# A change to a kernel

A Trainium2 kernel in raw Bass. Each change is traced through the code before it is run; then its result is given, and at the end why.

## The inputs

From the reference program:

~~~python
D_MODEL = 1024
BATCH = 1
SEQ = 512
DEPTH = 2
DEC_BATCH = 8
DEC_SEQ = 1
PAST_LEN = 4096
PAGE_SIZE = 128
N_MIXERS = 2
N_MLA_LAYERS = (DEPTH + 1) // 2
N_DIL_LAYERS = DEPTH // 2
MLA_HEADS = 16
MLA_NOPE = 64
MLA_ROPE = 32
MLA_VDIM = 64
MLA_Q_LORA = 384
MLA_KV_LORA = 256
ROPE_THETA = 10000.0
MLA_BLOCK_Q = 128
DIL_GROUPS = ((128, 1), (512, 4), (2048, 16))
DIL_HEADS = 8
DIL_HEAD_DIM = 64
D_FF = 4 * D_MODEL
EPS = 1e-6
NEG_INF = -1e30
kernel_name = "mla_dilated_swa_hybrid_step"
~~~

The reference program's inputs, by name, type and shape:

~~~text
x_prompt: float32 [1, 512, 1024]
x_sample: float32 [8, 1, 1024]
cache_mla_ckv: float32 [1, 320, 128, 256]
cache_mla_kpe: float32 [1, 320, 128, 32]
page_table: int32 [8, 32]
state_dil_kv_w128: float32 [1, 8, 128, 2, 8, 64]
state_dil_kv_w512: float32 [1, 8, 512, 2, 8, 64]
state_dil_kv_w2048: float32 [1, 8, 2048, 2, 8, 64]
mla_w_dq: float32 [1, 1024, 384]
mla_g_q: float32 [1, 384]
mla_w_uq: float32 [1, 384, 1536]
mla_w_dkv: float32 [1, 1024, 288]
mla_g_kv: float32 [1, 256]
mla_w_uk: float32 [1, 256, 16, 64]
mla_w_uv: float32 [1, 256, 16, 64]
mla_w_o: float32 [1, 1024, 1024]
dil_w_qkv: float32 [1, 1024, 4608]
dil_w_o: float32 [1, 512, 1024]
norm_mix: float32 [2, 1024]
norm_ffn: float32 [2, 1024]
ffn_w_up: float32 [2, 1024, 4096]
ffn_w_down: float32 [2, 4096, 1024]
norm_final: float32 [1024]
~~~

## The kernel

This version passes the check below. Parts that the changes do not touch are left out, as marked.

~~~python
from contextlib import ExitStack
import numpy as np
import concourse.bass as bass
from concourse import mybir
F32 = mybir.dt.float32
F32R = mybir.dt.float32r
I32 = mybir.dt.int32
ALU = mybir.AluOpType
ACT = mybir.ActivationFunctionType
AX = mybir.AxisListType.X
P = 128
NS = 8
NP = 512
T = NS + NP
HALF = T // 2
D = 1024
DT = D // P
FF = 4096
EPS = 1e-6
H, NOPE, ROPE, VD = 16, 64, 32, 64
QL, KVL = 384, 256
MLA_SCALE = float((NOPE + ROPE) ** -0.5)
PAST, PAGE = 4096, 128
GH, E = 8, 64
GROUPS = ((128, 1), (512, 4), (2048, 16))
DIL_SCALE = float(E ** -0.5)
KC = 8
MC = 256
WC = KC * MC
NB_T = NP // P
KPP = 8
NG = PAST // (P * KPP)
# ... lines 33 to 36 left out
NEG = -1e30
# ... lines 38 to 40 left out
    def at(self, name, back=0):
        base = self.n.get(name, 0) - back
        if self.i is not None and self.per.get(name):
            return self.i * self.per[name] + base
        return base
    def tick(self, name, k=1):
        self.n[name] = self.n.get(name, 0) + k
        return self.at(name)
# ... lines 49 to 58 left out
def program(nc, io):
    with ExitStack() as ctx:
        def sb(name, shape, dt=F32, at=None):
            return (at or ctx).enter_context(nc.sbuf_tensor(name, shape, dt))
        xT = sb("xT", [P, DT, T])
        tmp = sb("tmp", [P, 4, T])
        rstd = sb("rstd", [P, T])
# ... lines 66 to 70 left out
        whl = sb("whl", [P, 2, 2, WC], F32R)
        ident = sb("ident", [P, P])
        ones = sb("ones", [P, P])
        gains = sb("gains", [P, 5 * DT + 5])
        rope = sb("rope", [P, T])
        causal = sb("causal", [P, P])
        dist = sb("dist", [P, 1152])
        sdist = sb("sdist", [P, 3 * GH])
        half = sb("half", [P, 2, P])
        heads = sb("heads", [P, P])
        sq = sb("sq", [P, 2, T])
        mxs = sb("mxs", [P, 4])
        nbs = sb("nbs", [P, 4])
        den = sb("den", [P, 4])
        rden = sb("rden", [P, 4])
        idx = sb("idx", [P, NS * NG], I32)
        pti = sb("pti", [NS * NG, 8], I32)
        ptf = sb("ptf", [NS * NG, 8], F32)
        ptT = sb("ptT", [8, NS * NG], F32)
        sel = sb("sel", [8, P], F32)
        poff = sb("poff", [P, 1], F32)
        ctxH = ExitStack()
        hA = sb("hA", [P, DT, 2, T], F32R, ctxH)
# ... lines 94 to 101 left out
        xin = sb("xin", [P, NB_T, D], F32, cx)
        xsin = sb("xsin", [NS, D], F32, cx)
        cx.close()
        cm = ExitStack()
        ckvT = sb("ckvT", [P, 2, T], F32, cm)
# ... lines 107 to 113 left out
        cq = sb("cq", [P, 3, T], F32, cx)
# ... lines 115 to 119 left out
        onat = sb("onat", [P, NB_T, H * VD], F32, cx2)
        qh = sb("qh", [96, 4, T], F32, cx2)
# ... lines 122 to 160 left out
        total = sb("total", [P, 2, NB_T, GH], F32, cx)
# ... lines 162 to 168 left out
        ps = ctx.enter_context(nc.psum_tensor("ps", [P, 8, 512], F32))
# ... lines 170 to 172 left out
        qrep = sq[:].rearrange("p a n -> p (a n)")[:, 0:8 * P].rearrange("p (j h b) -> p j h b", j=8, h=H)
        prod = rstd[:, 0:3 * P].rearrange("p (k n) -> p k n", k=3)
        latent = rstd[:, 0:KVL]
        flat = tmp[:].rearrange("p a n -> p (a n)")
        pexp = flat[:, 0:4 * KPP * 32]
        pturn = flat[:, 4 * KPP * 32:8 * KPP * 32]
        peak = rstd[0:GH, 0:NP]
# ... lines 180 to 185 stand in the diff
            return hA[:, k, hl, :]
        def h_ffn(k, hl):
            return (hB if k < EARLY else hA)[:, k, hl, :]
        keyS = [dv[:, 0, i, :] for i in range(4)]
        queryS = [dv[:, 1 + i, :, :] for i in range(2)]
        prodKS = [sq[:, i, 0:GH * E] for i in range(2)]
        valS = [dv[:, 2, i, :] for i in range(4)] + [vend[:, i, :] for i in range(2)] + prodKS
        unit = ps[:].rearrange("p (u a) n -> p u a n", a=2)
        def cols(t, f):
            sl = bass.ds(f, 1) if not isinstance(f, int) else slice(f, f + 1)
            return t[:, sl, :].rearrange("p f (a b) -> p f a b", a=2)
        def part(t, f, hl):
            sl = bass.ds(f, 1) if not isinstance(f, int) else slice(f, f + 1)
            return t[:, sl, hl, :]
# ... lines 200 to 206 stand in the diff
        chunk_low = semaphore("chunk_low")
        first_chunk_used = semaphore("first_chunk_used")
        tile_summed = semaphore("tile_summed")
        tile_taken = semaphore("tile_taken")
        tile_ready = semaphore("tile_ready")
        tile_high = semaphore("tile_high")
        tile_low = semaphore("tile_low")
        squares_ready = semaphore("squares_ready")
        squares_used = semaphore("squares_used")
        norm_squared = semaphore("norm_squared")
        squares_added = semaphore("squares_added")
# ... lines 218 to 220 left out
        root_ready = semaphore("root_ready")
        pages_ready = semaphore("pages_ready")
# ... lines 223 to 225 left out
        probs_ready = semaphore("probs_ready")
# ... lines 227 to 230 left out
        output_taken = semaphore("output_taken")
# ... lines 232 to 234 left out
        dil_exp = semaphore("dil_exp")
# ... lines 236 to 253 left out
        keys_exp = semaphore("keys_exp")
# ... lines 255 to 296 left out
        def due(count):
            return not isinstance(count, int) or count > 0
        def full(slot):
            return [(lambda hl: whl[:, slot, hl, :], wraw[:, slot, :])]
        def narrow(slot):
            return [(lambda hl: whl[:, slot, hl, 0:KC * P], wraw[:, slot, 0:KC * P])]
        def swapped(out, raw, rope0):
            hr = ROPE // 2
            return [(lambda hl: out(hl)[..., P - ROPE - raw.shape[-1]:P - ROPE], raw),
                    (lambda hl: out(hl)[..., P - ROPE:P - hr], raw[..., rope0 + hr:rope0 + ROPE]),
                    (lambda hl: out(hl)[..., P - hr:P], raw[..., rope0:rope0 + hr])]
        def rotary(slot):
            return swapped(lambda hl: whl[:, slot, hl, 0:KC * P].rearrange("p (k m) -> p k m", k=KC),
                           wraw[:, slot, 0:KC * ROPE].rearrange("p (k m) -> p k m", k=KC), 0)
        def pair(slot):
            nq = 3 * 2 * (NOPE + ROPE)
# ... lines 313 to 319 stand in the diff
        def dil_unit(k):
            return k // 2, k % 2
        def far(b):
            return slice(NS + b, T, NB_T)
        block = ctx.enter_context(nc.Block())
        @block.tensor
        def _(pe):
            vw = View()
            def z_begin(u=None, every=False):
                if every:
                    pe.wait_ge(tile_taken, vw.at("tile_summed"))
                else:
                    if due(vw.at("tile_summed", 3)):
                        pe.wait_ge(tile_taken, vw.at("tile_summed", 3))
                return vw.n.get("tile_summed", 0) % 4 if u is None else u
            def z_end(ins):
                ins.then_inc(tile_summed, 1)
                vw.tick("tile_summed")
# ... lines 338 to 364 left out
            def norm_sum(nt):
                u = z_begin()
                for f in range(nt):
                    n = vw.tick("squares_ready")
                    pe.wait_ge(squares_ready, n)
                    for a in range(2):
                        ins = pe.matmul(ps[:, 2 * u + a, 0:HALF], ones[:], sq[:, (n - 1) % 2, a * HALF:(a + 1) * HALF],
                                        start=(f == 0), stop=(f == nt - 1))
                    if f < nt - 1:
                        ins.then_inc(squares_used, 1)
                z_end(ins)
            def split_ready(n):
# ... lines 377 to 397 stand in the diff
                for m in range(2):
# ... lines 399 to 431 stand in the diff
                u = z_begin()
                tok = slice(NS + t * P, NS + (t + 1) * P)
                for a in range(2):
                    c = slice(a * 512, (a + 1) * 512)
                    for k in range(2):
                        pe.matmul(ps[:, 2 * u + a, :], ckvH[:, k, 0, tok], hi[:, k, c], start=(k == 0), stop=False)
# ... lines 438 to 443 stand in the diff
                n = tok.stop - tok.start
                for k in range(2):
                    pe.transpose(ps[0:n, 2 * u, k * P:(k + 1) * P], ckvT[:, k, tok], ident[:])
                z_end(pe.transpose(ps[0:n, 2 * u, KVL:KVL + ROPE], kpeT[64:96, tok], ident[64:96, 64:96]))
            mark["latents"] = vw.at("tile_summed")
            slot_ = [0]
# ... lines 450 to 471 left out
            def turn(i):
# ... lines 473 to 476 left out
                for b in range(t + 1):
                    ins = pe.transpose(ps[:, 2 + i % 2, b * P:(b + 1) * P], pr[:, i % 2, b * P:(b + 1) * P], ident[:])
                ins.then_inc(turned_ready, 1)
            def values(i):
                h, t = i // NB_T, i % NB_T
                pe.wait_ge(turned_taken, i + 1)
                if due(i - 1):
                    pe.wait_ge(output_taken, i - 1)
                for b in range(t + 1):
                    ins = pe.matmul(ps[:, 4 + i % 2, 0:VD], pT[:, i % 2, b * P:(b + 1) * P],
# ... lines 487 to 492 stand in the diff
                if i % 8 in PROJECT and i < NI - 8:
                    project(PROJECT.index(i % 8))
                if i % 8 == 0 and i < NI:
                    pe.wait_ge(tile_taken, vw.at("tile_summed"))
                if i < NI:
                    scores(i)
# ... lines 499 to 508 left out
            mark["onat"] = vw.at("tile_summed")
# ... lines 510 to 522 left out
            pe.wait_ge(tile_taken, vw.at("tile_summed"))
            def score_group(n):
# ... lines 525 to 534 left out
                pe.matmul(out, qbd[b % 2][:, 8, :], KT[:, n % KR, KPP * KVL:], start=False, stop=True).then_inc(keys_scored, 1)
# ... lines 536 to 546 left out
            def sum_rows(b):
                pe.wait_ge(rows_ready, b + 1)
                c = (b % 2) * 64
                pe.matmul(ps[:, 6, c:c + 1], heads[:], rows[:, b % 2:b % 2 + 1], start=True, stop=True).then_inc(key_den_ready, 1)
# ... lines 551 to 595 left out
                                    pe.wait_ge(tile_taken, vw.at("tile_summed", 2))
                                    us = [(vw.n["tile_summed"] + mt) % 4 for mt in range(2)]
# ... lines 598 to 605 left out
                            vw.tick("tile_summed", 2)
# ... lines 607 to 615 left out
            def sample_step(tile):
                if tile == NEW_SCORES:
                    pe.wait_ge(products_ready, 1)
                    u = z_begin()
                    for hp in range(2):
                        ins = pe.matmul(ps[:, 2 * u, hp * 96:(hp + 1) * 96], half[:, hp, :],
                                        prodS[:].rearrange("p g t b -> p (g t b)"), start=(hp == 0), stop=True,
                                        skip_group_check=True)
# ... lines 624 to 650 left out
            for p_, (gi, part_) in enumerate(QKV):
# ... lines 652 to 656 left out
                pe.wait_ge(tile_taken, vw.at("tile_summed"))
                src = (dq, dk, None)[part_]
                def get(f, c):
                    return tmp[:, f, c] if src is None else src[:, gi, f, c]
# ... lines 661 to 663 left out
            pe.wait_ge(tile_taken, vw.at("tile_summed"))
# ... lines 665 to 704 left out
            def d_values(k, j):
# ... lines 706 to 710 left out
                for i, (g, t, kb, start, stop) in enumerate(d_blocks(k, j)):
                    for a in range(2):
                        h = 2 * p + a
                        ins = pe.matmul(ps[a * E:(a + 1) * E, 6 + kind, t * P:(t + 1) * P], dv[:, g, kb, h * E:(h + 1) * E],
                                        scT[:, n % 4, (2 * a + i) * P:(2 * a + i + 1) * P], start=start, stop=stop,
                                        skip_group_check=True)
# ... lines 717 to 745 left out
            vw.tick("tile_summed")
# ... lines 747 to 754 left out
        def _(sp):
            vw = View()
            copied = [0]
            def chunk(*pairs):
                vw.tick("w")
                slot = (vw.n["w"] - 1) % 2
                if due(vw.at("w", 2)):
                    sp.wait_ge(chunk_low, vw.at("w", 2))
                for off, (a, b), src in pairs:
                    dst = wraw[:, slot, off:off + a * b].rearrange("p (a b) -> p a b", a=a)
                    sp.dma_start(dst, src).then_inc(chunk_in[slot], 16)
            def wsrc(w, k0, k, c0, c):
                return w[k0 * P:(k0 + k) * P, :].rearrange("(k p) m -> p k m", p=P)[:, :, c0:c0 + c] \
                    if isinstance(c0, int) else \
                    w[k0 * P:(k0 + k) * P, :].rearrange("(k p) m -> p k m", p=P)[:, :, bass.ds(c0, c)]
            def state_copies():
                for gi, (w, d) in enumerate(GROUPS):
                    wb = min(w, PAST)
                    cuts = 4 if wb > 1024 else 1
                    run = (wb - 1) * 2 * GH * E // 16 // cuts
                    for b in range(NS):
                        src = io["state"][gi][b, 1:wb].rearrange("r c -> (r c)").rearrange(
                            "(u a n) -> u a n", u=cuts, a=16)
                        dst = io["ds"][gi][b, 0:wb - 1].rearrange("r c -> (r c)").rearrange(
                            "(u a n) -> u a n", u=cuts, a=16)
                        for u in range(cuts):
                            yield dst[u], src[u]
            copies = list(state_copies())
            def copy_some(n):
                for _ in range(n):
                    if copied[0] < len(copies):
# ... lines 786 to 804 stand in the diff
                chunk((0, (3, hd), wsrc(io["w_uq"], 0, 3, j * hd, hd)),
                      (3 * hd, (2, P), wsrc(io["w_uk"], 0, 2, j * P, P)))
                if j == 1:
                    sp.wait_ge(tile_taken, mark["latents"])
                    sp.dma_start(io["ckv_p"].rearrange("(t p) c -> p t c", p=P), natc[:, 0:NB_T, 0:KVL]).then_inc(latents_stored, 16)
                    sp.dma_start(io["kpe_p"].rearrange("(t p) c -> p t c", p=P), natc[:, 0:NB_T, KVL:]).then_inc(latents_stored, 16)
                    sp.dma_start(io["ckv_s"], natc[0:NS, NB_T, 0:KVL]).then_inc(latents_stored, 16)
                    sp.dma_start(io["kpe_s"], natc[0:NS, NB_T, KVL:]).then_inc(latents_stored, 16)
# ... lines 813 to 815 left out
            sp.wait_ge(tile_taken, mark["onat"])
            sp.dma_start(wukT, io["w_ukT"].rearrange("p (h c) -> p h c", h=H)).then_inc(wuk_in, 16)
            sp.wait_ge(group_summed, NG * (NS - 1))
            sp.dma_start(wuv, wsrc(io["w_uv"], 0, 2, 0, H * VD)).then_inc(wuv_in, 16)
# ... lines 820 to 831 left out
            def store_nat(slot, *pairs):
                sp.wait_ge(tile_taken, mark["rows"].pop(0))
                for dst, src in pairs:
                    sp.dma_start(dst, src).then_inc(rows_stored if slot is None else nat_stored[slot], 16)
# ... lines 836 to 855 left out
            def load_keys(n):
                if n >= 4:
                    sp.wait_ge(keys_used, n - 3)
                sp.dma_start(keyS[n % 4], state_rows(n // NS, n % NS, 0)).then_inc(keyS_in[n % 4], 16)
            def load_queries(i):
                if i % 2 == 0:
                    sp.wait_ge(nat_stored[(i // 2) % 2], 16 * (i // 4 + 1))
# ... lines 863 to 879 left out
            for p, (gi, part_) in enumerate(QKV):
# ... lines 881 to 892 left out
                if p == 1:
                    sp.wait_ge(tile_taken, mark["ffn0"])
# ... lines 895 to 897 left out
                if p == 7:
                    sp.wait_ge(keys_summed, 3 * NS)
# ... lines 900 to 906 left out
            for s_ in range(2):
                sp.wait_ge(nat_stored[s_], NATS[s_] * 16)
# ... lines 909 to 911 left out
            sp.wait_ge(tile_taken, mark["last"])
            sp.dma_start(io["yp"].rearrange("(t p) d -> p t d", p=P), yn[:, 0:NB_T, :]).then_inc(rows_stored, 16)
            sp.dma_start(io["ys"], yn[0:NS, NB_T, :]).then_inc(rows_stored, 16)
            sp.wait_ge(latents_stored, 4 * 16)
            sp.wait_ge(states_copied, 16 * len(copies))
            sp.wait_ge(rows_stored, 16 * (2 + ST_V))
        @block.vector
        def _(dve):
            vw = View()
            def link(ins):
                ins.then_inc(dve_step, 1)
                dve.wait_ge(dve_step, vw.tick("dve_step"))
            def z_take(u=None):
                u = vw.n.get("tile_summed", 0) % 4 if u is None else u
                dve.wait_ge(tile_summed, vw.tick("tile_summed"))
                return u
            def free(ins):
                ins.then_inc(tile_taken, 1)
            def zt(u):
                return unit[:, u:u + 1, :, 0:HALF]
            def slot_begin():
                n = vw.tick("a")
# ... lines 934 to 940 stand in the diff
                x, y = tmp[:, 0, :], tmp[:, 1, :]
                free(dve.tensor_scalar(cols(tmp, 0), zt(u), 1.0 / width, EPS, ALU.mult, ALU.add))
# ... lines 943 to 953 stand in the diff
                if f:
                    dve.wait_ge(norm_squared, n)
                    if f > 1:
                        dve.wait_ge(squares_added, vw.at("squares_added"))
                    dve.tensor_tensor(square_sum, square_sum, squared[f % 2], ALU.add).then_inc(squares_added, 1)
                    vw.tick("squares_added")
            def norm_lo(f, g, h):
                dve.wait_ge(norm_high, vw.tick("norm_high"))
                dve.scalar_tensor_tensor(out=h(f, 1), in0=xT[:, f, :], scalar=gains[:, g + f:g + f + 1],
# ... lines 963 to 981 stand in the diff
            def rotate(u, out):
                r2 = lambda t: t.rearrange("p (a b) -> p a b", a=2)
# ... lines 984 to 1012 stand in the diff
                free(dve.tensor_copy(natc[0:n, t, :], ps[0:n, 2 * u, 0:KVL + ROPE]))
            def projected(j, step):
# ... lines 1015 to 1022 stand in the diff
                else:
                    dve.tensor_copy(kh[0:NOPE, (2 * j) % 4, :], ps[0:NOPE, 2 * u, :])
                    free(dve.tensor_copy(kh[0:NOPE, (2 * j + 1) % 4, :], ps[NOPE:P, 2 * u, :]))
            for step in range(3):
                projected(0, step)
            for i in range(NI + 1):
                if i < NI:
# ... lines 1030 to 1034 left out
                    dve.tensor_scalar(nbs[:, i % 4:i % 4 + 1], mxs[:, i % 4:i % 4 + 1], -MLA_SCALE, None,
                                      ALU.mult).then_inc(max_ready, 1)
                if i % 8 in PROJECT and i < NI - 8:
                    projected(i // 8 + 1, PROJECT.index(i % 8))
                if i >= 1:
# ... lines 1040 to 1042 left out
                    dve.reciprocal(rden[:, (i - 1) % 4:(i - 1) % 4 + 1], den[:, (i - 1) % 4:(i - 1) % 4 + 1]).then_inc(reciprocal_ready, 1)
            for f in range(DT):
                s_ = slot_begin()
# ... lines 1046 to 1052 left out
            dve.tensor_tensor(prod[64:96, 2, :].rearrange("p (h b) -> p h b", h=H), qS[64:96, :, :],
                              kpeT[64:96, 0:NS].rearrange("p (o b) -> p o b", o=1).to_broadcast([32, H, NS]),
                              ALU.mult).then_inc(new_products, 1)
# ... lines 1056 to 1146 left out
            def mlp(last=False):
                rsqrt(D)
                for hf in range(2):
                    def up(i):
                        for j in range(4):
                            u = z_take()
                            s_ = slot_begin()
                            out = cols(tmp, s_)
                            free(dve.scalar_tensor_tensor(out=out, in0=zt(u), scalar=0.0, in1=rooted(u), op0=ALU.max, op1=ALU.mult))
                            dve.wait_ge(tile_taken, vw.at("tile_summed"))
                            dve.tensor_tensor(tmp[:, s_, :], tmp[:, s_, :], tmp[:, s_, :], ALU.mult).then_inc(tile_ready, 1)
                    loop(dve, vw, 4, {"tile_summed": 4, "a": 4}, up)
                    if hf == 0:
                        loop(dve, vw, 2, {"tile_summed": 4}, lambda i: [residual(i * 4 + j) for j in range(4)])
# ... lines 1161 to 1203 left out
                    dve.wait_ge(tile_taken, vw.at("tile_summed"))
# ... lines 1205 to 1213 left out
                    dve.wait_ge(tile_taken, vw.at("tile_summed"))
# ... lines 1215 to 1218 left out
                    dve.wait_ge(tile_taken, vw.at("tile_summed"))
# ... lines 1220 to 1232 left out
                    dve.wait_ge(tile_taken, vw.at("tile_summed"))
# ... lines 1234 to 1249 left out
                        dve.wait_ge(tile_taken, vw.at("tile_summed"))
# ... lines 1251 to 1295 left out
            def d_out(k):
                p, kind = dil_unit(k)
                dve.wait_ge(dil_values_used, 4 * (k + 1))
                dst = oFar[:, p, :] if kind else tmp[:, (a0 + p) % 4, NS:]
# ... lines 1300 to 1319 left out
            dve.tensor_tensor(byq(share[:, 1, :]), bybl(ps[0:GH, 1, :]), byq(peak), ALU.subtract).then_inc(peak_ready, 1)
# ... lines 1321 to 1326 left out
            dve.tensor_tensor(share[:, 1, :], share[:, 1, :], peak, ALU.mult).then_inc(shares_ready, 1)
# ... lines 1328 to 1335 left out
            for f in range(4):
                s_ = slot_begin()
                dve.tensor_copy(tmp[:, s_, 0:NS], oSd[:, f, :]).then_inc(tile_ready, 1)
# ... lines 1339 to 1345 left out
            def final(f):
                scaled(tmp[:, f % 4, :], xT[:, f, :], 4 * DT + f).then_inc(final_ready, 1)
# ... lines 1348 to 1356 left out
        def _(act):
            vw = View()
            landed = [0, 0]
            def split_w(z=True):
                c = vw.n.get("w", 0)
                kind = KINDS[c] if vw.i is None and c < len(KINDS) else full
                if z:
                    act.wait_ge(tile_summed, vw.at("tile_summed"))
                slot = c % 2
                vw.tick("w")
                vw.tick(f"chunk_in{slot}", PIECES[kind])
                n = vw.at(f"chunk_in{slot}")
                act.wait_ge(chunk_in[slot], n * 16)
                for dst, src in kind(slot):
                    ins = act.activation(dst(0), src, ACT.Copy)
                ins.then_inc(chunk_high, 1)
            def split(dst, src, z=False):
                n = vw.tick("a")
                if z:
                    act.wait_ge(tile_taken, vw.tick("tile_summed"))
                else:
                    act.wait_ge(tile_ready, vw.tick("tile_ready"))
# ... lines 1379 to 1398 stand in the diff
                act.wait_ge(tile_taken, ready)
                if f >= 3:
                    act.wait_ge(squares_added, n)
                act.activation(squared[f % 2] if f else square_sum, xT[:, f, :], ACT.Square).then_inc(norm_squared, 1)
                if f == DT - 1:
# ... lines 1404 to 1430 stand in the diff
            split_w()
            act.wait_ge(latents_stored, 4 * 16)
            for i in range(NI + 2):
                if i < NI:
                    t = i % NB_T
                    act.wait_ge(max_ready, i + 1)
                    if due(i - 1):
# ... lines 1438 to 1440 left out
                    act.activation(pr[:, i % 2, 0:(t + 1) * P], ps[:, i % 2, 0:(t + 1) * P], ACT.Exp,
                                   bias=nbs[:, i % 4:i % 4 + 1], scale=MLA_SCALE,
                                   accum_out=den[:, i % 4:i % 4 + 1]).then_inc(probs_ready, 1)
                if 1 <= i <= NI:
# ... lines 1445 to 1449 left out
                    act.activation(pT[:, j % 2, 0:w], ps[:, 2 + j % 2, 0:w], ACT.Copy).then_inc(turned_taken, 1)
                if i >= 2:
# ... lines 1452 to 1455 left out
                    act.activation(onat[:, t, h * VD:(h + 1) * VD], ps[:, 4 + j % 2, 0:VD], ACT.Copy,
                                   scale=rden[:, j % 4:j % 4 + 1]).then_inc(output_taken, 1)
                if i % 8 == 7 and i < NI - 8:
                    vw.tick("tile_summed", 3)
# ... lines 1460 to 1463 left out
            act.wait_ge(tile_summed, vw.tick("tile_summed"))
            u = (vw.n["tile_summed"] - 1) % 4
# ... lines 1466 to 1471 left out
            vw.tick("tile_summed")
# ... lines 1473 to 1481 left out
            for b in range(NS):
# ... lines 1483 to 1485 left out
                act.activation(pnew[:, b % 2:b % 2 + 1], newT[:, b:b + 1], ACT.Exp, bias=nbias[0:32, b % 2:b % 2 + 1],
                               scale=MLA_SCALE)
                act.activation(pexp, ps[:, 2 * (b % 2):2 * (b % 2) + 2, :].rearrange("p a n -> p (a n)"), ACT.Exp,
                               bias=nbias[:, b % 2:b % 2 + 1], scale=MLA_SCALE,
                               accum_out=rows[:, b % 2:b % 2 + 1]).then_inc(keys_exp, 1)
# ... lines 1491 to 1499 left out
            res0 = vw.at("tile_summed")
            for c in range(4):
                vw.tick("tile_summed", 2)
# ... lines 1503 to 1509 left out
                    act.wait_ge(tile_summed, vw.at("tile_summed"))
# ... lines 1511 to 1516 left out
                vw.tick("tile_summed")
# ... lines 1518 to 1523 left out
                                vw.tick("tile_summed")
# ... lines 1525 to 1530 left out
                            vw.tick("tile_summed", 2)
# ... lines 1532 to 1535 left out
                    res = vw.at("tile_summed")
# ... lines 1537 to 1541 left out
                        vw.tick("tile_summed", 2)
# ... lines 1543 to 1549 left out
            vw.tick("tile_summed")
            root()
            for p_, (gi, part_) in enumerate(QKV):
                for c in range(2):
                    tile = 4 * p_ + 2 * c
                    vw.tick("tile_summed", 2 + units_after(tile))
                    if tile == MAX_SPREAD:
                        act.wait_ge(exponents_ready, 1)
                        act.activation(sS[:], sS[:], ACT.Exp, scale=DIL_SCALE)
                        act.activation(sN[:], sN[:], ACT.Exp, scale=DIL_SCALE).then_inc(sample_exp, 1)
                    split_w()
                    vw.tick("tile_summed", units_after(tile + 1))
                vw.tick("tile_summed", 1 + (len(kept_tiles(gi)) if part_ == 1 else NB_T if part_ == 2 else 0))
            def d_exp(k, i):
# ... lines 1564 to 1568 left out
                for a in range(2):
                    h = 2 * p + a
                    act.activation(sc[:, k % 3, a, c], sc[:, k % 3, a, c], ACT.Exp, bias=nb[:, k % 3, t, a:a + 1],
                                   scale=DIL_SCALE, accum_out=total[:, kind, t, h:h + 1]).then_inc(dil_exp, 1)
            def d_taken(k, j):
# ... lines 1574 to 1579 left out
                act.activation(two(scT[:, n % 4, :]), two(ps[:, 4 + n % 2, :]), ACT.Copy).then_inc(dil_turn_taken, 1)
# ... lines 1581 to 1587 left out
            act.activation(share, share, ACT.Exp, scale=DIL_SCALE).then_inc(shares_exp, 1)
            for f in range(4):
                split(hA[:, f, 0, :], tmp[:, slot(), :])
            res0 = vw.at("tile_summed")
            act.wait_ge(rows_stored, 16 * ST_V)
            for c in range(2):
                vw.tick("tile_summed", 4)
# ... lines 1595 to 1599 left out
            vw.tick("tile_summed")
            root()
        @block.gpsimd
        def _(pool):
# ... lines 1604 to 1606 left out
            def split_w():
                c = vw.n.get("w", 0)
                kind = KINDS[c] if vw.i is None and c < len(KINDS) else full
                pool.wait_ge(chunk_high, vw.tick("w"))
                for dst, src in kind(c % 2):
                    ins = sub(dst(1), src, dst(0))
                ins.then_inc(chunk_low, 1)
            def split(dst, src, hi):
                pool.wait_ge(tile_high, vw.tick("a"))
                sub(dst, src, hi).then_inc(tile_low, 1)
            def slot():
# ... lines 1618 to 1630 stand in the diff
            pool.wait_ge(tile_taken, mark["onat"])
            for n in range(NS * NG):
                if n == 6:
                    pool.wait_ge(tile_taken, mark["qlat"])
                if due(n - GR + 1):
                    pool.wait_ge(group_summed, n - GR + 1)
                where = bass.IndirectOffsetOnAxis(ap=idx[:, n:n + 1], axis=0)
                pool.indirect_dma_start(gat[:, n % GR, 0:KPP * KVL], None, io["ckv_pool"], where).then_inc(gather_in[n % GR], 16)
                pool.indirect_dma_start(gat[:, n % GR, KPP * KVL:], None, io["kpe_pool"], where).then_inc(gather_in[n % GR], 16)
# ... lines 1640 to 1666 left out
def constants():
    half = ROPE // 2
# ... lines 1669 to 1671 left out
    rope = np.zeros((P, T), np.float32)
# ... lines 1673 to 1676 left out
    causal = np.where(i[None, :] <= i[:, None], 0.0, 10 * NEG).astype(np.float32)
# ... lines 1678 to 1680 left out
    before, here = table(dd <= 0, dd + P), table(dd >= 0, dd)
# ... lines 1682 to 1694 left out
def kernel(**inputs):
# ... lines 1696 to 1720 left out
    io, feed = {}, {}
    for name, x in arrays.items():
        x = np.ascontiguousarray(x)
        feed[f"in_{name}"] = x
        io[name] = nc.dram_tensor(f"in_{name}", x.shape, mybir.dt.from_np(x.dtype), kind="ExternalInput").ap()
    for name, shape in outs.items():
        io[name] = nc.dram_tensor(f"out_{name}", shape, F32, kind="ExternalOutput").ap()
    io["q_scr"] = nc.dram_tensor("q_scratch", (6, 4 * GH * E), F32, kind="Internal").ap()
# ... lines 1729 to 1740 left out
~~~

## The check

Each version is built for the chip and then run in the instruction-level simulator with its race detector on. The run must end, and the outputs must be finite and agree with the reference within bounds. A version can fail by a data race, a semaphore race, a deadlock, NaN or inf, wrong values, a read of memory that it has not written, or a refusal by the build. The simulator fills memory that was never written with NaN and refuses most reads of bytes that still belong to an earlier tile.

## Change 1, to the kernel above

~~~diff
--- before.py
+++ after.py
@@ -180,6 +180,9 @@
         share = sq[0:GH].rearrange("p a n -> p (a n)")[:, 0:2 * NP].rearrange("p (k n) -> p k n", k=2)
         whole_den = sc[0:GH, 0, 0, 0:NP]
         spread = rope[0:GH, 0:4 * P]
+        token_squares = [den[:, t:t + 1] for t in range(NB_T)] + [rden[0:NS, 0:1]]
+        token_diag = [onat[:, 0, t * P:(t + 1) * P] for t in range(NB_T)] + [onat[0:NS, 1, 0:NS]]
+        root_kv = onat[:, 3, 0:T]
         square_sum = sq[:, 0, :]
         squared = [rstd[:], sq[:, 1, :]]
         def h_mix(k, hl):
@@ -200,7 +203,14 @@
         mark = {}
         def semaphore(name):
             return ctx.enter_context(nc.semaphore(name))
-        tokens_in = semaphore("tokens_in")
+        ident_in = semaphore("ident_in")
+        tokens_in = [semaphore(f"tokens_in{t}") for t in range(NB_T)]
+        samples_in = semaphore("samples_in")
+        tables_in = semaphore("tables_in")
+        tokens_squared = semaphore("tokens_squared")
+        diag_ready = semaphore("diag_ready")
+        cq_high = semaphore("cq_high")
+        cq_low = semaphore("cq_low")
         constants_in = semaphore("constants_in")
         pages_in = semaphore("pages_in")
         chunk_high = semaphore("chunk_high")
@@ -313,7 +323,7 @@
             return swapped(lambda hl: whl[:, slot, hl, 0:3 * MC].rearrange("p (k m) -> p k m", m=P),
                            wraw[:, slot, 0:nq].rearrange("p (k m) -> p k m", m=NOPE + ROPE), NOPE) + \
                 [(lambda hl: whl[:, slot, hl, 3 * MC:3 * MC + 2 * P], wraw[:, slot, nq:nq + 2 * P])]
-        KINDS = [full, narrow, full, rotary, full] + [pair] * (H // 2)
+        KINDS = [full, rotary, full, narrow, full] + [pair] * (H // 2)
         PIECES = {narrow: 1, full: 1, rotary: 1, pair: 2}
         DU = GH
         FIRST = (1, 2, 3, 0)
@@ -377,21 +387,33 @@
                 pe.wait_ge(tile_low, vw.tick("a", n))
             hA_k = h_mix
             def square_total(u):
-                pe.wait_ge(squares_added, (DT - 1) * vw.tick("norms"))
+                pe.wait_ge(squares_added, (DT - 1) * vw.tick("sums"))
                 for a in range(2):
                     ins = pe.matmul(ps[:, 2 * u + a, 0:HALF], ones[:], sq[:, 0, a * HALF:(a + 1) * HALF], start=True, stop=True)
                 ins.then_inc(tile_summed, 1)
-            def first_linear(rhs, early):
+            def token_total(u):
+                pe.wait_ge(diag_ready, 1)
+                c = 0
+                for t in (NB_T, *range(NB_T)):
+                    n = NS if t == NB_T else P
+                    cuts = [0, HALF - c, n] if c < HALF < c + n else [0, n]
+                    for k0, k1 in zip(cuts, cuts[1:]):
+                        a, c0 = divmod(c + k0, HALF)
+                        ins = pe.matmul(ps[:, 2 * u + a, c0:c0 + k1 - k0], ones[0:n, :], token_diag[t][:, k0:k1],
+                                        start=True, stop=True, skip_group_check=True)
+                    c += n
+                ins.then_inc(tile_summed, 1)
+            def first_linear(rhs, early, total=square_total):
                 slot = w_begin()
                 hi, lo = wparts(slot, 0, KC, MC)
                 n = vw.n["tile_summed"]
                 us = [(n + 1) % 4, (n + 2) % 4]
-                lows = DT * vw.n.get("norms", 0)
+                lows = DT * (vw.tick("norms") - 1)
                 cs = [slice(m * P, (m + 1) * P) for m in range(2)]
                 pe.wait_ge(tile_taken, vw.at("tile_summed", 2))
                 pe.wait_ge(norm_low, lows + early)
                 whole(us[0], lambda k: hi[:, k, cs[0]], lambda k: lo[:, k, cs[0]], rhs, range(early), stop=False)
-                square_total(n % 4)
+                total(n % 4)
                 pe.wait_ge(tile_taken, vw.at("tile_summed", 1))
                 whole(us[1], lambda k: hi[:, k, cs[1]], lambda k: lo[:, k, cs[1]], rhs, range(early), stop=False)
                 pe.wait_ge(norm_low, lows + DT)
@@ -399,33 +421,29 @@
                     whole(us[m], lambda k: hi[:, k, cs[m]], lambda k: lo[:, k, cs[m]], rhs, range(early, DT),
                           start=False).then_inc(tile_summed, 1)
                 vw.tick("tile_summed", 3)
-            pe.wait_ge(constants_in, 16 * 11)
-            pe.wait_ge(tokens_in, 32)
+            pe.wait_ge(ident_in, 16)
+            pe.wait_ge(samples_in, 16)
             u = z_begin()
             for f in range(DT):
                 ins = pe.transpose(ps[:, 2 * u, f * NS:(f + 1) * NS], xsin[:, f * P:(f + 1) * P], ident[0:NS, 0:NS])
             z_end(ins)
-            for f in range(DT):
-                if f % 2 == 0:
-                    u = z_begin()
-                for t in range(NB_T):
-                    ins = pe.transpose(ps[:, 2 * u + f % 2, t * P:(t + 1) * P], xin[:, t, f * P:(f + 1) * P], ident[:])
-                if f % 2:
-                    z_end(ins)
-            first_linear(hA_k, DT - 1)
+            for t in range(NB_T):
+                pe.wait_ge(tokens_in[t], 16)
+                u = z_begin()
+                for f in range(DT):
+                    ins = pe.transpose(ps[:, 2 * u + f // 4, (f % 4) * P:(f % 4 + 1) * P], xin[:, t, f * P:(f + 1) * P], ident[:])
+                z_end(ins)
+            pe.wait_ge(constants_in, 32)
+            first_linear(hA_k, 4, token_total)
             linear(KC, 1, P, hA_k)
+            norm_sum(2)
             linear(KC, 2, MC, hA_k)
             linear(KC, 1, P, hA_k)
-            norm_sum(3)
-            norm_sum(2)
-            split_ready(5)
+            pe.wait_ge(tables_in, 16 * 8)
             pe.wait_ge(pages_ready, 1)
             u = z_begin()
             z_end(pe.transpose(ps[0:8, 2 * u, 0:NS * NG], ptf[:], ident[0:NS * NG, 0:NS * NG]))
-            pe.wait_ge(tile_taken, vw.at("tile_summed"))
-            u = z_begin()
-            z_end(pe.matmul(ps[:, 2 * u, 0:NS * NG], sel[:], ptT[:], start=True, stop=True))
-            mark["idx"] = vw.at("tile_summed")
+            split_ready(2)
             slot = w_begin()
             hi, lo = wparts(slot, 0, 2, H * VD)
             for t in range(NB_T):
@@ -438,6 +456,13 @@
                         pe.matmul(ps[:, 2 * u + a, :], ckvH[:, k, 0, tok], lo[:, k, c], start=False, stop=False)
                         ins = pe.matmul(ps[:, 2 * u + a, :], ckvH[:, k, 1, tok], hi[:, k, c], start=False, stop=(k == 1))
                 z_end(ins)
+                if t == 0:
+                    pe.wait_ge(tile_taken, vw.at("tile_summed", 1))
+                    u = z_begin()
+                    z_end(pe.matmul(ps[:, 2 * u, 0:NS * NG], sel[:], ptT[:], start=True, stop=True))
+                    mark["idx"] = vw.at("tile_summed")
+                if t == 1:
+                    norm_sum(3)
             for t in range(NB_T + 1):
                 u = z_begin()
                 tok = slice(0, NS) if t == NB_T else slice(NS + t * P, NS + (t + 1) * P)
@@ -487,6 +512,7 @@
                                     v[:, b, h * VD:(h + 1) * VD], start=(b == 0), stop=(b == t))
                 ins.then_inc(output_ready, 1)
             pe.wait_ge(tile_taken, vw.at("tile_summed"))
+            pe.wait_ge(cq_low, 3)
             for step in range(3):
                 project(step)
             for i in range(NI + 2):
@@ -786,19 +812,22 @@
                         dst, src = copies[copied[0]]
                         sp.dma_start(dst, src).then_inc(states_copied, 16)
                         copied[0] += 1
-            sp.dma_start(xin[:], io["xp"].rearrange("(t p) d -> p t d", p=P)).then_inc(tokens_in, 16)
-            sp.dma_start(xsin[:], io["xs"]).then_inc(tokens_in, 16)
-            for dst, name in ((ident, "ident"), (ones, "ones"), (gains, "gains"), (rope, "rope"),
-                              (causal, "causal"), (dist, "dist"), (sdist, "sdist"), (heads, "heads")):
-                sp.dma_start(dst[:], io[name]).then_inc(constants_in, 16)
-            sp.dma_start(half[:], io["half"].rearrange("p (a b) -> p a b", a=2)).then_inc(constants_in, 16)
-            sp.dma_start(sel[:], io["sel"]).then_inc(constants_in, 16)
-            sp.dma_start(poff[:], io["poff"]).then_inc(constants_in, 16)
+            sp.dma_start(ident[:], io["ident"]).then_inc(ident_in, 16)
+            chunk((0, (KC, MC), wsrc(io["w_dkv"], 0, KC, 0, MC)))
+            for t in range(NB_T):
+                sp.dma_start(xin[:, t, :], io["xp"][t * P:(t + 1) * P, :]).then_inc(tokens_in[t], 16)
+                if t == 0:
+                    sp.dma_start(xsin[:], io["xs"]).then_inc(samples_in, 16)
+            sp.dma_start(ones[:], io["ones"]).then_inc(constants_in, 16)
+            sp.dma_start(gains[:], io["gains"]).then_inc(constants_in, 16)
+            chunk((0, (KC, ROPE), wsrc(io["w_dkv"], 0, KC, KVL, ROPE)))
+            for dst, name in ((rope, "rope"), (causal, "causal"), (dist, "dist"), (sdist, "sdist"), (heads, "heads"),
+                              (sel, "sel"), (poff, "poff")):
+                sp.dma_start(dst[:], io[name]).then_inc(tables_in, 16)
+            sp.dma_start(half[:], io["half"].rearrange("p (a b) -> p a b", a=2)).then_inc(tables_in, 16)
             sp.dma_start(pti[:], io["pt"]).then_inc(pages_in, 16)
             chunk((0, (KC, MC), wsrc(io["w_dq"], 0, KC, 0, MC)))
             chunk((0, (KC, P), wsrc(io["w_dq"], 0, KC, MC, P)))
-            chunk((0, (KC, MC), wsrc(io["w_dkv"], 0, KC, 0, MC)))
-            chunk((0, (KC, ROPE), wsrc(io["w_dkv"], 0, KC, KVL, ROPE)))
             chunk((0, (2, H * VD), wsrc(io["w_uv"], 0, 2, 0, H * VD)))
             hd = 2 * (NOPE + ROPE)
             for j in range(H // 2):
@@ -934,7 +963,7 @@
                 if due(vw.at("a", 4)):
                     dve.wait_ge(tile_low, vw.at("a", 4))
                 return (vw.n["a"] - 1) % 4
-            def rsqrt(width):
+            def rsqrt(width, root=rstd[:]):
                 if due(vw.at("a")):
                     dve.wait_ge(tile_low, vw.at("a"))
                 u = z_take()
@@ -943,11 +972,11 @@
                 dve.wait_ge(tile_taken, vw.at("tile_summed"))
                 dve.reciprocal(y, x).then_inc(inverse_ready, 1)
                 dve.wait_ge(root_ready, vw.tick("root_ready"))
-                link(dve.scalar_tensor_tensor(out=y, in0=rstd[:], scalar=-0.5, in1=rstd[:], op0=ALU.mult, op1=ALU.mult))
+                link(dve.scalar_tensor_tensor(out=y, in0=root, scalar=-0.5, in1=root, op0=ALU.mult, op1=ALU.mult))
                 link(dve.tensor_tensor(y, y, x, ALU.mult))
-                link(dve.scalar_tensor_tensor(out=rstd[:], in0=y, scalar=1.5, in1=rstd[:], op0=ALU.add, op1=ALU.mult))
-            def scaled(out, src, g):
-                return dve.scalar_tensor_tensor(out=out, in0=src, scalar=gains[:, g:g + 1], in1=rstd[:],
+                link(dve.scalar_tensor_tensor(out=root, in0=y, scalar=1.5, in1=root, op0=ALU.add, op1=ALU.mult))
+            def scaled(out, src, g, root=rstd[:]):
+                return dve.scalar_tensor_tensor(out=out, in0=src, scalar=gains[:, g:g + 1], in1=root,
                                                 op0=ALU.mult, op1=ALU.mult)
             def add_square(f):
                 n = vw.tick("norm_squared")
@@ -963,19 +992,24 @@
                                          in1=h(f, 0).bitcast(F32), op0=ALU.mult, op1=ALU.subtract).then_inc(norm_low, 1)
             def rooted(u):
                 return rstd[:].rearrange("p (f a b) -> p f a b", f=1, a=2)
-            dve.wait_ge(constants_in, 16 * 11)
             u = z_take()
             free(dve.tensor_copy(xT[:, :, 0:NS], ps[:, 2 * u, 0:DT * NS].rearrange("p (f b) -> p f b", f=DT)))
-            for f in range(0, DT, 2):
+            for t in range(NB_T):
                 u = z_take()
-                free(dve.tensor_copy(xT[:, f:f + 2, NS:], ps[:, 2 * u:2 * u + 2, :]))
+                free(dve.tensor_copy(xT[:, :, NS + t * P:NS + (t + 1) * P].rearrange("p (a f) c -> p a f c", a=2),
+                                     ps[:, 2 * u:2 * u + 2, :].rearrange("p a (f c) -> p a f c", c=P)))
+            dve.wait_ge(ident_in, 16)
+            dve.wait_ge(tokens_squared, NB_T + 1)
+            for t in range(NB_T + 1):
+                n = NS if t == NB_T else P
+                ins = dve.tensor_scalar(token_diag[t], ident[0:n, 0:n], token_squares[t], None, ALU.mult)
+            ins.then_inc(diag_ready, 1)
+            dve.wait_ge(constants_in, 32)
             for f in range(DT):
-                add_square(f)
                 norm_lo(f, 0, h_mix)
+            dve.wait_ge(pages_in, 16)
+            dve.tensor_copy(ptf[:], pti[:]).then_inc(pages_ready, 1)
             rsqrt(D)
-            for f in range(3):
-                u = z_take()
-                free(dve.tensor_tensor(cols(cq, f), zt(u), rooted(u), ALU.mult))
             for f in range(2):
                 u = z_take()
                 free(dve.tensor_tensor(cols(ckvT, f), zt(u), rooted(u), ALU.mult))
@@ -984,29 +1018,38 @@
                 dve.tensor_tensor(r2(rt[64:96, 0, :]), ps[96:128, 2 * u:2 * u + 2, 0:HALF], r2(rope[96:128, :]), ALU.mult)
                 link(dve.tensor_tensor(r2(rt[64:96, 1, :]), ps[64:96, 2 * u:2 * u + 2, 0:HALF], r2(rope[64:96, :]), ALU.mult))
                 return dve.tensor_tensor(out, rt[64:96, 0, :], rt[64:96, 1, :], ALU.add)
+            dve.wait_ge(tables_in, 16 * 8)
             u = z_take()
             free(rotate(u, kpeT[64:96, :]))
             dve.wait_ge(tile_taken, vw.at("tile_summed"))
             link(dve.tensor_tensor(kpeT[64:96, :], kpeT[64:96, :], rstd[64:96, :], ALU.mult))
-            rsqrt(QL)
-            for f in range(3):
-                s_ = slot_begin()
-                scaled(tmp[:, s_, :], cq[:, f, :], 5 * DT + f).then_inc(tile_ready, 1)
-            rsqrt(KVL)
+            rsqrt(KVL, root_kv)
             for f in range(2):
                 vw.tick("a")
-                scaled(ckvT[:, f, :], ckvT[:, f, :], 5 * DT + 3 + f).then_inc(tile_ready, 1)
+                scaled(ckvT[:, f, :], ckvT[:, f, :], 5 * DT + 3 + f, root_kv).then_inc(tile_ready, 1)
+            for f in range(3):
+                u = z_take()
+                free(dve.tensor_tensor(cols(cq, f), zt(u), rooted(u), ALU.mult))
+            u = z_take()
+            free(dve.tensor_copy(ptT[:], ps[0:8, 2 * u, 0:NS * NG]))
+            for f in range(3):
+                g = 5 * DT + f
+                dve.wait_ge(cq_high, f + 1)
+                dve.scalar_tensor_tensor(out=hA[:, f, 1, :], in0=cq[:, f, :], scalar=gains[:, g:g + 1],
+                                         in1=hA[:, f, 0, :].bitcast(F32), op0=ALU.mult, op1=ALU.subtract).then_inc(cq_low, 1)
+            def take_v(t):
+                u = z_take()
+                free(dve.tensor_copy(v[:, t, :].rearrange("p (a b) -> p a b", a=2), ps[:, 2 * u:2 * u + 2, :]))
+            take_v(0)
+            u = z_take()
+            free(dve.tensor_scalar(idx[:], ps[:, 2 * u, 0:NS * NG], float(PAGE // KPP), poff[:, 0:1], ALU.mult, ALU.add))
+            take_v(1)
+            rsqrt(QL)
+            link(dve.tensor_tensor(rope[64:128, :], rope[64:128, :], rstd[64:128, :], ALU.mult))
+            take_v(2)
+            take_v(3)
             for s_ in range(4):
                 dve.tensor_copy(kh[64:96, s_, :], kpeT[64:96, NS:])
-            dve.wait_ge(pages_in, 16)
-            dve.tensor_copy(ptf[:], pti[:]).then_inc(pages_ready, 1)
-            u = z_take()
-            free(dve.tensor_copy(ptT[:], ps[0:8, 2 * u, 0:NS * NG]))
-            u = z_take()
-            free(dve.tensor_scalar(idx[:], ps[:, 2 * u, 0:NS * NG], float(PAGE // KPP), poff[:, 0:1], ALU.mult, ALU.add))
-            for t in range(NB_T):
-                u = z_take()
-                free(dve.tensor_copy(v[:, t, :].rearrange("p (a b) -> p a b", a=2), ps[:, 2 * u:2 * u + 2, :]))
             for t in range(NB_T + 1):
                 u = z_take()
                 n = NS if t == NB_T else P
@@ -1015,8 +1058,9 @@
                 u = z_take(3)
                 if step < 2:
                     h = 2 * j + step
-                    dve.tensor_copy(qh[0:NOPE, h % 4, :].rearrange("p (a b) -> p a b", a=2),
-                                    ps[0:NOPE, 2 * u:2 * u + 2, 0:HALF])
+                    half_ = lambda x: x.rearrange("p (a b) -> p a b", a=2)
+                    dve.tensor_tensor(half_(qh[0:NOPE, h % 4, :]), ps[0:NOPE, 2 * u:2 * u + 2, 0:HALF], half_(rstd[0:NOPE, :]),
+                                      ALU.mult)
                     free(rotate(u, qh[64:96, h % 4, :]))
                     dve.wait_ge(tile_taken, vw.at("tile_summed"))
                     link(dve.tensor_copy(qS[:, h, :], qh[:, h % 4, 0:NS]))
@@ -1379,20 +1423,9 @@
                 act.activation(dst, src, ACT.Copy).then_inc(tile_high, 1)
             def slot():
                 return vw.n.get("a", 0) % 4
-            def root():
+            def root(dst=rstd[:]):
                 act.wait_ge(inverse_ready, vw.tick("inverse_ready"))
-                act.activation(rstd[:], tmp[:, 1, :], ACT.Sqrt).then_inc(root_ready, 1)
-            def squares(src, nt, zs):
-                for f in range(nt):
-                    n = vw.tick("squares_ready")
-                    act.wait_ge(tile_taken, zs - nt + 1 + f if nt == DT and zs > 8 else zs)
-                    if due(n - 2 - vw.n.get("norms", 0)):
-                        act.wait_ge(squares_used, n - 2 - vw.n.get("norms", 0))
-                    if vw.n.get("norms", 0) and f < 2:
-                        act.wait_ge(tile_summed, vw.at("tile_summed"))
-                    act.activation(sq[:, (n - 1) % 2, :], src(f), ACT.Square).then_inc(squares_ready, 1)
-                vw.tick("norms")
-                vw.tick("tile_summed")
+                act.activation(dst, tmp[:, 1, :], ACT.Sqrt).then_inc(root_ready, 1)
             def norm_square(f, ready):
                 vw.tick("norm_squared")
                 n = (DT - 1) * vw.n.get("tiles_normed", 0) + f - 2
@@ -1404,27 +1437,49 @@
                     vw.tick("tiles_normed")
             def norm_hi(f, g, h):
                 act.activation(h(f, 0), xT[:, f, :], ACT.Copy, scale=gains[:, g + f:g + f + 1]).then_inc(norm_high, 1)
-            act.wait_ge(constants_in, 16 * 11)
+            scratch = tmp[:].rearrange("p a n -> p (a n)")[:, 0:D]
+            def token_square(t, src):
+                act.activation(scratch[0:src.shape[0], :], src, ACT.Square, accum_out=token_squares[t]).then_inc(tokens_squared, 1)
             split_w(z=False)
+            act.wait_ge(samples_in, 16)
+            token_square(NB_T, xsin[:])
+            for t in range(NB_T):
+                act.wait_ge(tokens_in[t], 16)
+                act.wait_ge(tokens_squared, t + 1)
+                token_square(t, xin[:, t, :])
             split_w(z=False)
-            vw.tick("tile_summed", 5)
+            act.wait_ge(constants_in, 32)
+            act.wait_ge(tile_taken, 5)
             for f in range(DT):
-                norm_square(f, 2 + f // 2)
                 norm_hi(f, 0, h_mix)
+            vw.tick("tile_summed", 6)
+            root()
+            vw.tick("tile_summed", 2)
+            split_w()
+            act.wait_ge(tile_taken, 8)
+            for f in range(2):
+                act.activation(sq[:, f, :], ckvT[:, f, :], ACT.Square).then_inc(squares_ready, 1)
             vw.tick("tile_summed")
-            root()
-            for n in (2, 1, 2, 1):
-                vw.tick("tile_summed", n)
-                split_w()
-            squares(lambda f: cq[:, f, :], 3, vw.at("tile_summed"))
-            squares(lambda f: ckvT[:, f, :], 2, vw.at("tile_summed") - 1)
-            root()
-            for f in range(3):
-                split(hA[:, f, 0, :], tmp[:, slot(), :])
-            root()
+            split_w()
+            root(root_kv)
             for f in range(2):
                 split(ckvH[:, f, 0, :], ckvT[:, f, :])
-            vw.tick("tile_summed", 2 + NB_T)
+            vw.tick("tile_summed", 3)
+            split_w()
+            vw.tick("tile_summed")
+            act.wait_ge(tile_taken, vw.at("tile_summed"))
+            for f in range(3):
+                g = 5 * DT + f
+                act.activation(hA[:, f, 0, :], cq[:, f, :], ACT.Copy, scale=gains[:, g:g + 1]).then_inc(cq_high, 1)
+            for f in range(3):
+                if f < 2:
+                    act.wait_ge(squares_used, 1)
+                else:
+                    act.wait_ge(squares_used, 2)
+                act.activation(sq[:, f % 2, :], cq[:, f, :], ACT.Square).then_inc(squares_ready, 1)
+            split_w()
+            root()
+            vw.tick("tile_summed", 3 + NB_T)
             split_w()
             vw.tick("tile_summed", NB_T + 1)
             vw.tick("tile_summed", 3)
@@ -1618,13 +1673,11 @@
                 return vw.n.get("a", 0) % 4
             def h_tile(f, c=slice(0, T)):
                 split(hA[:, f, 1, c], tmp[:, slot(), c], hA[:, f, 0, c])
-            for n in range(6):
+            for n in range(4):
                 split_w()
-            for f in range(3):
-                h_tile(f)
             for f in range(2):
                 split(ckvH[:, f, 1, :], ckvT[:, f, :], ckvH[:, f, 0, :])
-            for n in range(H // 2 - 1):
+            for n in range(H // 2 + 1):
                 split_w()
             for f in range(DT):
                 h_tile(f, slice(NS, T))
~~~

### Trace

**1. Hunks in order.**
- Aliases: `token_squares` (den columns 0-3, rden[0:8,0]), `token_diag` (onat[:,0,0:512], onat[0:8,1,0:8]), `root_kv` (onat[:,3,0:520]).
- Semaphores: `tokens_in` becomes a list; ident_in, samples_in, tables_in, tokens_squared, diag_ready, cq_high and cq_low are new.
- `KINDS`: rotary and narrow swap places.
- PE: `token_total`; a `total` argument; "norms" split from "sums"; per-token transposes; norm_sum(2), norm_sum(3) and the page tiles move; `cq_low` wait.
- SP: DMA order, w_dkv first.
- DVE: `root` argument, diagonals, no first `add_square`, new order, q's norm folded into `rope` and `qh`.
- ACT: `squares` removed, token squares, cq hi pieces. Pool: 4 split_w, 2 splits, 9 split_w.

**2. Tile numbering.** PE: tile 0 samples, 1-4 tokens, 5 total, 6-7 w_dkv, 8 rotary, 9 norm_sum(2), 10-11 and 12 w_dq, 13 ptT, 14 v0, 15 idx, 16 v1, 17 norm_sum(3), 18-19 v2 and v3, 20-24 natural rows. DVE takes: 0; 1-4; rsqrt(D) 5; ckvT 6-7; kpe 8; rsqrt(KVL) 9; cq 10-12; ptT 13; take_v(0) 14; idx 15; take_v(1) 16; rsqrt(QL) 17; 18; 19; then 20-24. Each tile meets its own consumer.

**3. ACT's counts.** After `tick 6` and `tick 2`, split_w for chunk 2 (slot 0) waits for tile_summed 8; chunk 0 was last read by tiles 6-7. Chunk 3 waits for 9, and chunk 1 served tile 8. Chunk 4 waits for 12, and chunk 2 served 10-11. Chunk 5 waits for 13, and chunk 3 served 12. Chunk 6 waits for 13+7=20, and chunk 4 served v through tile 19. The kinds full, rotary, full, narrow, full agree with SP's chunk order. Pool makes 4+9=13 splits, the same as 5+8 chunks.

**4. token_total columns.** Samples take c=0..8. t=0 takes 8..136. t=1 begins at 136 and crosses HALF=260: cuts [0,124,128], so bank a=0 gets 136..260 and a=1 gets 0..4. t=2 gives a=1, 4..132; t=3 gives 132..260. Every `start=True` clears bits over the bank, as the Trainium skill's PSUM page says, but not data; nothing accumulates on these columns afterwards, so the values stand. `ones` is covered by `pe.wait_ge(constants_in, 32)`, the diagonals by diag_ready.

**5. PSUM reuse in first_linear.** n=5, so the total uses u=1 and us=[2,3]. Waiting for tile_taken 3 frees unit 2 (tile 2) and unit 1 (tile 1); waiting for 4 frees unit 3. lows=8*(1-1)=0, early=4. On the next norm lows=8, and `square_total` wants 7*1 from squares_added. DVE and ACT both dropped the first round of norm_squared and squares_added, so ACT's tiles_normed also starts at 0. Agreed.

**6. Do the aliases destroy live data?** DVE writes onat after z_take of tiles 0-4 and `dve.wait_ge(tokens_squared, NB_T + 1)`; thus every read of xin and xsin is done even where onat shares their bytes. ACT's scratch is tmp[:,0] plus 504 words of slot 1; each square waits for the previous by `tokens_squared, t + 1`, and rsqrt(D) writes tmp only after all five. root_kv is read for the last time by `scaled` on ckvT, before DVE writes cq. Attention writes onat much later.

**7. squares semaphores.** ckvT gives squares_ready 1 and 2 in sq[0], sq[1]; norm_sum(2) increments squares_used once. The cq round is n=3,4,5 in sq[0], sq[1], sq[0]. f=0 needs squares_used 1. f=1 overwrites what n=2 read; is that closed? The count of 1 does not cover it, but ACT has already waited for tile_taken 13, which follows DVE's take of tile 9. f=2 waits for 2, given by the first matmul pair of norm_sum(3).

**8. Deadlock around norm_sum(3).** PE must pass tiles 13-16 first. idx waits for tile_taken 15-1=14, that is ptT freed. DVE frees ptT before it waits for cq_high; ACT sends cq_high after tile_taken 13, before its squares. take_v(0) and take_v(1) need no ACT square. tile_low 2 comes from Pool's ckvH splits, after four split_w; ACT issues those in the same relative order. Besides tile_summed 13 and ACT's earlier squares, ACT's chunk 5 needs SP, which waits for chunk_low 4. The chain ends.

**9. hA reuse.** ACT overwrites hA[:,0:3,0] after tile_taken 13, so PE's reads up to tile 12 and DVE's norm_lo reads are over. DVE's lo piece waits for cq_high f+1, and PE waits for `cq_low, 3` before project.

**10. Arithmetic.** cq is scaled by the D root while rstd still holds it, because KVL used root_kv; kpeT likewise. q is linear in cq, so multiplying the nope rows by rstd[0:64] and rope[64:128] by rstd gives the QL norm. The key rotation reads rope before that multiplication, on the same engine, and the multiplication is linked. `spread` touches only rows 0-7. ACT rewrites rstd for QL only after inverse_ready, behind DVE's cq work. prod and latent reuse rstd after the projections.

**11. Slot counter "a".** It falls from 5 to 2 on PE, DVE, ACT and Pool together: DVE ticks 2, ACT splits 2, Pool 2, split_ready(2). The slots are taken modulo 4 from each counter; where `a0` is set is left out.

**12. Constants.** tables_in counts seven plus `half`, 8. PE and DVE wait for it before sel, poff and rope. gains is covered for ACT and DVE by constants_in 32. Whether Pool's omitted lines name a constant is not shown.

**13. cq lives longer.** ACT squares cq while DVE may run take_v(0) and take_v(1). If v shared bytes with cq this would race; v's allocation is left out. The kh copies now follow rsqrt(QL), hence all squares of cq.

**14. New operands.** The xT copy has three free dimensions on each side and one PSUM input; `qh` has one PSUM and one SBUF input; the diagonal takes a [n,1] scalar. All fit VectorE's rules.

**15. Weighing.** No printed line shows a fault. The riskiest new access is the diagonal write into onat over xin's possible bytes, closed by `dve.wait_ge(tokens_squared, NB_T + 1)` with the five tile takes. The remaining doubt is the unseen place of v relative to cq, which would be a data race. The forecast is a pass.

Verdict before the run: it passes the check (chance of passing: 77 in 100).

### Result

The version read memory that it had not written, or went out of bounds.

~~~text
RuntimeError: Attempt to read data for sbuf tensor whl (id: 12) accessed memory that's partially uninitialized
~~~

## Trying a fix

The message names `whl`, the split weights, as partly unwritten where it is read; it gives no columns. The changed `KINDS` makes chunk 1 `rotary`, the first writer of slot 1. With a raw width of 32, `swapped` writes columns 64-96, 96-112 and 112-128 of each 128-column block, so columns 0-64 stay unwritten in both pieces. `linear(KC, 1, P, hA_k)` then, likely, loads whole blocks. Before the change, `narrow` filled all 1024 columns of slot 1 first, and `rotary` left its old values below. The repair must give those columns finite data before `chunk_low`; `rotate` reads only PSUM rows 64-128, so the values are free. Filling them inside `rotary` keeps the new order and existing semaphores. `full`, `narrow` and `pair` leave no such gap.

~~~diff
--- before.py
+++ after.py
@@ -317,6 +317,8 @@
                     (lambda hl: out(hl)[..., P - hr:P], raw[..., rope0:rope0 + hr])]
         def rotary(slot):
-            return swapped(lambda hl: whl[:, slot, hl, 0:KC * P].rearrange("p (k m) -> p k m", k=KC),
-                           wraw[:, slot, 0:KC * ROPE].rearrange("p (k m) -> p k m", k=KC), 0)
+            out = lambda hl: whl[:, slot, hl, 0:KC * P].rearrange("p (k m) -> p k m", k=KC)
+            raw = wraw[:, slot, 0:KC * ROPE].rearrange("p (k m) -> p k m", k=KC)
+            return [(lambda hl: out(hl)[..., 0:ROPE], raw),
+                    (lambda hl: out(hl)[..., ROPE:2 * ROPE], raw)] + swapped(out, raw, 0)
         def pair(slot):
             nq = 3 * 2 * (NOPE + ROPE)
~~~

Two extra copies of the 32 raw columns fill columns 0-64 of every block, in the high piece by ACT and in the low piece by Pool, before the last instruction raises `chunk_high` or `chunk_low`. No count changes, since each kind still increments once and `PIECES` is untouched. The extra products reach only PSUM rows 0-64, which nothing reads. The remaining risk is a later fault hidden so far, such as the unseen place of `v` beside `cq`. Chance of passing: 82 in 100.

The patched version passed the check.

The run confirms that `whl` is no longer read unwritten and that no hidden fault stops the check; the patched version was not run on a chip. It keeps the new chunk order, at two more small copies on ACT and two small subtractions on Pool: the low piece is made by `sub`, so it is not a copy of the raw columns. The patch changes no value that the kernel uses. It only gives defined bytes to columns whose products nothing reads, which is what the check asks for. "The repair must give those columns finite data" is too strong: a matmul over columns 64-127 alone, with `rotate` changed to read its rows where they land, would also do. "`narrow` filled all 1024 columns of slot 1" is wrong about the size: each piece of a slot has `WC`, that is 2048, columns, and `narrow` fills the first 1024, the ones that a rotary chunk uses. The body of `linear` is left out and its whole-block read was guessed, marked as likely; the pass after filling only columns 0 to 63 of each block bears it out.

## Why change 1 failed

The rule comes from "The check": a plain matmul's read of memory that was never written is refused, whether or not its result is used. So what a chunk's split leaves out of a block counts as soon as the matmul takes the block whole. Before the change, the w_dq weights that `narrow` had left in slot 1 protected the read.

On a chip, `lhsT.T @ rhs` sends stationary column m to output row m only. Leftover bytes could spoil rows 0 to 63, while `rotate` reads rows 64 to 95 and 96 to 127. Only the checker objects; not run on a chip.

The trace in hindsight. Step 3 stopped short. It says "The kinds full, rotary, full, narrow, full agree with SP's chunk order" and leaves the kinds there. That settles which source goes with which kind, and the release of old chunks, but not which bytes of `whl` each kind writes. It was assumed that a chunk's split covers all that its matmul reads. Listing the columns that `swapped` writes, for the first chunk in each slot, would have shown the gap.

Step 15's "No printed line shows a fault" is false, and so is its forecast of a pass: the printed `KINDS`, `swapped` and `rotary` show the unwritten columns, and the printed call `linear(KC, 1, P, hA_k)` asks for blocks of `P` columns. Step 15 names the diagonal write into `onat` as the riskiest access; neither run objected to it. The doubt in step 13 about `v` and `cq` is not what the message reports, and the patched version passed without a change there.

To carry over. When chunks that share a buffer slot are reordered, list the columns that each kind writes against those its matmul reads, beginning with the first use of each slot: an earlier full write may have been filling a later partial one's gaps.
